# Ordering the shared weight-sum buffer between the first two trips of the seven-product gate/up FFN stage on VectorE

A Trainium2 kernel in raw Bass, reviewed for correctness before it was run.

## The reference

~~~python
import jax, jax.numpy as jnp
from jax import lax
import numpy as np
D_MODEL = 1024
BATCH = 1
SEQ = 1024
DEPTH = 1
SB_HEADS = 8
SB_HEAD_DIM = 64
SB_WIDTH = SB_HEADS * SB_HEAD_DIM
MLA_HEADS = 4
MLA_NOPE_DIM = 128
MLA_ROPE_DIM = 64
MLA_QK_DIM = MLA_NOPE_DIM + MLA_ROPE_DIM
MLA_V_DIM = 128
MLA_Q_RANK = 384
MLA_KV_RANK = 256
MLA_WIDTH = MLA_HEADS * MLA_V_DIM
MIX_WIDTH = SB_WIDTH + MLA_WIDTH
IN_PROJ_WIDTH = 3 * SB_WIDTH + MLA_Q_RANK + MLA_KV_RANK + MLA_ROPE_DIM
D_FF = -(-8 * D_MODEL // (3 * 256)) * 256
N_MOD = 6
BLOCK_Q = 128
ROPE_THETA = 10000.0
EPS = 1e-6
kernel_name = "hymba_sb_mla_adaln_layer"
def rms_norm(x, g):
    xf = x.astype(jnp.float32)
    y = xf * lax.rsqrt(jnp.mean(xf * xf, axis=-1, keepdims=True) + EPS)
    return (y * g.astype(jnp.float32)).astype(x.dtype)
def apply_rope(x, positions):
    half = x.shape[-1] // 2
    freqs = 1.0 / (ROPE_THETA ** (jnp.arange(half, dtype=jnp.float32) / half))
    ang = positions.astype(jnp.float32)[:, :, None, None] * freqs
    cos, sin = jnp.cos(ang), jnp.sin(ang)
    xf = x.astype(jnp.float32)
    x1, x2 = xf[..., :half], xf[..., half:]
    return jnp.concatenate([x1 * cos - x2 * sin, x2 * cos + x1 * sin], axis=-1).astype(x.dtype)
def stick_breaking_attention(q, k, v):
    S = q.shape[1]
    scale = SB_HEAD_DIM ** -0.5
    outs = []
    for i in range(S // BLOCK_Q):
        q0 = i * BLOCK_Q
        kend = q0 + BLOCK_Q
        z = jnp.einsum('bthd,bshd->bhts', q[:, q0:kend], k[:, :kend]).astype(jnp.float32) * scale
        t_idx = q0 + jnp.arange(BLOCK_Q)[:, None]
        s_idx = jnp.arange(kend)[None, :]
        strict = s_idx < t_idx
        log_beta = jax.nn.log_sigmoid(z)
        log_1m = jnp.where(strict, jax.nn.log_sigmoid(-z), 0.0)
        after = lax.cumsum(log_1m, axis=3, reverse=True) - log_1m
        w = jnp.where(strict, jnp.exp(log_beta + after), 0.0)
        outs.append(jnp.einsum('bhts,bshd->bthd', w.astype(v.dtype), v[:, :kend]))
    return jnp.concatenate(outs, axis=1)
def causal_softmax_attention(q, k, v):
    S = q.shape[1]
    scale = MLA_QK_DIM ** -0.5
    outs = []
    for i in range(S // BLOCK_Q):
        q0 = i * BLOCK_Q
        kend = q0 + BLOCK_Q
        s = jnp.einsum('bthd,bshd->bhts', q[:, q0:kend], k[:, :kend]).astype(jnp.float32) * scale
        causal = jnp.arange(kend)[None, :] <= (q0 + jnp.arange(BLOCK_Q))[:, None]
        p = jax.nn.softmax(jnp.where(causal, s, -jnp.inf), axis=-1)
        outs.append(jnp.einsum('bhts,bshd->bthd', p.astype(v.dtype), v[:, :kend]))
    return jnp.concatenate(outs, axis=1)
def setup_inputs(seed: int = 0) -> dict:
    key = jax.random.key(seed)
    ks = jax.random.split(key, 24)
    f32 = jnp.float32
    def w(k, shape, fan_in):
        return jax.random.normal(k, shape, f32) * (fan_in ** -0.5)
    def gain(k, n):
        return 1.0 + 0.01 * jax.random.normal(k, (DEPTH, n), f32)
    x = jax.random.normal(ks[0], (BATCH, SEQ, D_MODEL), f32)
    c = jax.random.normal(ks[1], (BATCH, D_MODEL), f32)
    offsets = jax.random.randint(ks[2], (BATCH, 1), 0, 512, dtype=jnp.int32)
    positions = offsets + jnp.arange(SEQ, dtype=jnp.int32)[None, :]
    return {
        "x": x,
        "c": c,
        "positions": positions,
        "w_ada": w(ks[3], (DEPTH, D_MODEL, N_MOD * D_MODEL), D_MODEL) * 0.5,
        "b_ada": 0.01 * jax.random.normal(ks[4], (DEPTH, N_MOD * D_MODEL), f32),
        "norm_attn": gain(ks[5], D_MODEL),
        "norm_ffn": gain(ks[6], D_MODEL),
        "w_in": w(ks[7], (DEPTH, D_MODEL, IN_PROJ_WIDTH), D_MODEL),
        "q_a_norm": gain(ks[8], MLA_Q_RANK),
        "w_q_up": w(ks[9], (DEPTH, MLA_Q_RANK, MLA_HEADS * MLA_QK_DIM), MLA_Q_RANK),
        "kv_a_norm": gain(ks[10], MLA_KV_RANK),
        "w_kv_up": w(ks[11], (DEPTH, MLA_KV_RANK, MLA_HEADS * (MLA_NOPE_DIM + MLA_V_DIM)), MLA_KV_RANK),
        "q_norm": gain(ks[12], MLA_QK_DIM),
        "k_nope_norm": gain(ks[13], MLA_NOPE_DIM),
        "k_rope_norm": gain(ks[14], MLA_ROPE_DIM),
        "out_norm_sb": gain(ks[15], SB_WIDTH),
        "out_norm_mla": gain(ks[16], MLA_WIDTH),
        "w_out": w(ks[17], (DEPTH, MIX_WIDTH, D_MODEL), MIX_WIDTH),
        "w_gate": w(ks[18], (DEPTH, D_MODEL, D_FF), D_MODEL),
        "w_up": w(ks[19], (DEPTH, D_MODEL, D_FF), D_MODEL),
        "w_down": w(ks[20], (DEPTH, D_FF, D_MODEL), D_FF),
    }
def reference(x, c, positions, w_ada, b_ada, norm_attn, norm_ffn, w_in, q_a_norm, w_q_up,
              kv_a_norm, w_kv_up, q_norm, k_nope_norm, k_rope_norm, out_norm_sb, out_norm_mla,
              w_out, w_gate, w_up, w_down):
    B, S, _ = x.shape
    for l in range(DEPTH):
        mod = jax.nn.silu(c) @ w_ada[l] + b_ada[l]
        shift1, scale1, gate1, shift2, scale2, gate2 = [m[:, None, :] for m in jnp.split(mod, N_MOD, axis=-1)]
        h = rms_norm(x, norm_attn[l]) * (1.0 + scale1) + shift1
        proj = h @ w_in[l]
        cuts = np.cumsum([SB_WIDTH, SB_WIDTH, SB_WIDTH, MLA_Q_RANK, MLA_KV_RANK]).tolist()
        q_sb, k_sb, v_sb, c_q, c_kv, k_rope = jnp.split(proj, cuts, axis=-1)
        q_sb = q_sb.reshape(B, S, SB_HEADS, SB_HEAD_DIM)
        k_sb = k_sb.reshape(B, S, SB_HEADS, SB_HEAD_DIM)
        v_sb = v_sb.reshape(B, S, SB_HEADS, SB_HEAD_DIM)
        o_sb = stick_breaking_attention(q_sb, k_sb, v_sb).reshape(B, S, SB_WIDTH)
        q = (rms_norm(c_q, q_a_norm[l]) @ w_q_up[l]).reshape(B, S, MLA_HEADS, MLA_QK_DIM)
        kv = (rms_norm(c_kv, kv_a_norm[l]) @ w_kv_up[l]).reshape(B, S, MLA_HEADS, MLA_NOPE_DIM + MLA_V_DIM)
        k_nope, v_mla = kv[..., :MLA_NOPE_DIM], kv[..., MLA_NOPE_DIM:]
        q = rms_norm(q, q_norm[l])
        k_nope = rms_norm(k_nope, k_nope_norm[l])
        k_rope = rms_norm(k_rope, k_rope_norm[l])[:, :, None, :]
        q = jnp.concatenate([q[..., :MLA_NOPE_DIM], apply_rope(q[..., MLA_NOPE_DIM:], positions)], axis=-1)
        k_rope = jnp.broadcast_to(apply_rope(k_rope, positions), (B, S, MLA_HEADS, MLA_ROPE_DIM))
        k = jnp.concatenate([k_nope, k_rope], axis=-1)
        o_mla = causal_softmax_attention(q, k, v_mla).reshape(B, S, MLA_WIDTH)
        mixed = jnp.concatenate([rms_norm(o_sb, out_norm_sb[l]), rms_norm(o_mla, out_norm_mla[l])], axis=-1)
        x = x + gate1 * (mixed @ w_out[l])
        h = rms_norm(x, norm_ffn[l]) * (1.0 + scale2) + shift2
        ffn = (jax.nn.silu(h @ w_gate[l]) * (h @ w_up[l])) @ w_down[l]
        x = x + gate2 * ffn
    return x
_drawn_inputs = setup_inputs
def setup_inputs(seed=0):
    import zlib
    import numpy as np
    out = dict(_drawn_inputs(seed))
    spreads = {}
    factors = {'b_ada': 3.931,
     'norm_attn': 8.0,
     'norm_ffn': 8.0,
     'q_a_norm': 8.0,
     'kv_a_norm': 8.0,
     'q_norm': 8.0,
     'k_nope_norm': 8.0,
     'k_rope_norm': 8.0,
     'out_norm_sb': 8.0,
     'out_norm_mla': 8.0}
    for name, (base, spread) in spreads.items():
        noise = np.random.default_rng([zlib.crc32(name.encode()), seed]).standard_normal(out[name].shape)
        drawn = base * np.exp(spread * noise) if base else spread * noise
        out[name] = __import__('jax').numpy.asarray(drawn.astype(out[name].dtype))
    for name, factor in factors.items():
        out[name] = (out[name] * factor).astype(out[name].dtype)
    return out
~~~

## The kernel before

This version failed with a data race:

~~~text
RaceCondition: Single-core race (core 0)
WRITE(ssum_207) without proper synchronization with prior op READ(ssum_207) which is DVE instruction #728, but this WRITE is only synchronized with DVE instructions through #726.
Prior Instruction I-4661 : DVE TensorTensor wait:S[g_h]>=2 out=[dt.float32r@slL1_216_set:[[512, 128], [1, 512]]] in=[dt.float32@ssum_207_set:[[2048, 128], [1, 512]], dt.float32r@slH1_209_set:[[512, 128], [1, 512]]] op=AluOpType.subtract  update:S[g_l]++1
Current Instruction I-4678 : DVE TensorTensor wait:S[sraw_in1]>=16 out=[dt.float32@ssum_207_set:[[2048, 128], [1, 512]]] in=[dt.float32@sraw1_206_set+1024:[[2048, 128], [1, 512]], dt.float32@sraw1_206_set+1536:[[2048, 128], [1, 512]]] op=AluOpType.add  update:S[g_s]++1
~~~

Parts that the change does not touch are left out, as marked.

~~~python
import numpy as np
from contextlib import ExitStack
import concourse.bass as bass
from concourse import mybir
F32 = mybir.dt.float32
F32R = mybir.dt.float32r
BF16 = mybir.dt.bfloat16
I32 = mybir.dt.int32
ALU = mybir.AluOpType
ACT = mybir.ActivationFunctionType
AX = mybir.AxisListType
P = 128
S = 1024
D = 1024
NT = S // P
KD = D // P
SBH, SBD = 8, 64
MH, NOPE, ROPE, VD = 4, 128, 64, 128
QK = NOPE + ROPE
QR, KVR = 384, 256
DFF = 2816
NF = DFF // P
EPS = 1e-6
HALF = ROPE // 2
NEG = -1e30
PRIME = 2
C_C, C_B, C_GA, C_GF, C_QA, C_KVA, C_KN = 0, 8, 56, 64, 72, 75, 77
C_ON = 78
NCOL = 86
R_Q, R_KR, R_FREQ = 0, QK, QK + ROPE
NROW = R_FREQ + HALF
W_COLS = [1536, 1664, 1792, 1920, 2048, 2112] + [128 * t for t in range(8)]
N_T = len(W_COLS)
N_V = 4
V_COL = 1024
N_IN = N_T + 2 * N_V
N_UP = 5
N_OUT = KD
H_OUT = N_IN
H_GU = H_OUT + N_OUT
N_STD = 2
NSU = NF - N_STD
NQ = 7
Q_S2, Q_S1, Q_G1, Q_S3, Q_G2, Q_U2, Q_S4 = range(NQ)
B_U2, B_E, B_A, B_C, B_D = range(5)
Q_BANK = [B_U2, B_E, B_A, B_C, B_A, B_D, B_E]
O_BANK = [5, 6, 7, B_U2, B_C, B_A, B_D, B_E]
UP_RAW = [N_T + 5, N_T + 7, N_T + 9, N_T + 11, N_T + 12]
WIN_RAW = [r for r in range(N_IN + N_UP) if r not in UP_RAW]
# ... lines 50 to 69 left out
UNITS = [(e, i) for e in range(2) for i in ORDER0]
NU = len(UNITS)
LAG = 3
NM, NS = MH // 2 * NU, SBH // 2 * NU
WARM = 40
BLOCKS = [NT - i for _, i in UNITS]
# ... lines 76 to 78 left out
SPLIT_AT = {(0, 2): ("q", 0, 1), (0, 4): ("k", 0, 1), (0, 9): ("r", 1, 0), (0, 10): ("q", 1, 0), (0, 12): ("k", 1, 0),
            (1, 1): ("q", 1, 1), (1, 3): ("k", 1, 1), (1, 10): ("stick q", 0, 0), (1, 12): ("stick k", 0, 0)}
SPLIT_ORDER = [("r", 0, 0), ("q", 0, 0), ("k", 0, 0)] * 2 + list(SPLIT_AT.values())
SB_Q, SB_K, SB_OUT = 4, 6, 11
HEAD_DMAS = 5
OUT_GROUP = 4
SINGLE0 = SBH * NT // OUT_GROUP - NT // OUT_GROUP
MLA_GROUPS = [(1, c) for c in range(4)] + [(0, c) for c in range(4)]
MLA_BANK = [1, 3, 5, 1, 3, 0, 2, 1]
STICK_GROUPS = [(0, c) for c in range(4)] + [(1, c) for c in range(4)]
STICK_BANK = [3, 0, 2, 1]
def build(nc, xT, cols_d, rows_d, pos_d, ada1_d, ada2_d, win_d, qup_d, kvup_d, wout_d, gu_d, down_d, x2_d, t_d, out_d):
# ... lines 91 to 128 left out
    WH = [at(f"WH{s}", [P, D], F32R, 10 + 8 * s) for s in range(2)]
    WL = [at(f"WL{s}", [P, D], F32R, 14 + 8 * s) for s in range(2)]
# ... lines 131 to 147 left out
    UQH = at("UQH", [P, 3, MH * QK], F32R, 106)
    UQL = at("UQL", [P, 3, MH * QK], F32R, 115)
    UKH = at("UKH", [P, 2, D], F32R, 124)
    UKL = at("UKL", [P, 2, D], F32R, 132)
    LH = [at(f"LH{s}", [P, 5, P], F32R, 10 + 2.5 * s) for s in range(2)]
    LL = [at(f"LL{s}", [P, 5, P], F32R, 15 + 2.5 * s) for s in range(2)]
# ... lines 154 to 158 left out
    QN = at("QN", [P, MH, S], F32, 142)
    KN = at("KN", [P, MH, S], F32, 158)
    VM = at("VM", [P, NT, MH * VD], F32, 174)
    QRK = at("QRK", [P, 3, S], F32, 190)
    VS = at("VS", [P, NT, SBH * SBD], F32, 66)
    pm = [at(f"pm{s}", [P, S], F32, 10 + 4 * s) for s in range(2)]
    pmT = [at(f"pmT{s}", [P, S], F32, 18 + 4 * s) for s in range(2)]
    KRH = [at("KRH0", [P, S], F32R, 98), at("KRH1", [P, S], F32R, 26)]
    KRL = [at("KRL0", [P, S], F32R, 102), at("KRL1", [P, S], F32R, 30)]
# ... lines 168 to 203 left out
    ssum = at("ssum", [P, 4, 512], F32, 118)
    slH = [at(f"slH{q}", [P, 512], F32R, 90 + 4 * q) for q in range(NQ)]
    slL = [at(f"slL{q}", [P, 512], F32R, 92 + 4 * q) for q in range(NQ)]
    s1 = at("s1", [P, 512], F32, 10)
    u2 = at("u2", [P, 512], F32, 12)
# ... lines 209 to 218 left out
    TH = [at(f"TH{s}", [P, 512], F32R, kb) for s, kb in enumerate((134, 62))]
    TL = [at(f"TL{s}", [P, 512], F32R, kb) for s, kb in enumerate((136, 64))]
# ... lines 221 to 223 left out
    ps = ctx.enter_context(nc.psum_tensor("ps", [P, 8, 512], F32))
    def pair(b, n=S):
        return ps[:, b:b + 2, :].rearrange("p b n -> p (b n)")[:, 0:n]
    names = """small_in pool_const trig_args trig_done silu_c_done x_sq x_add x_turned stat_ms stat_r stat_diag stat_bc silu_zero ada_part acc1_done mod1_mm a1_done
# ... lines 228 to 232 left out
        n_sq n_ms n_r n_scaled n_mm n_h n_l o_sq o_ms o_r o_scaled o_mm mix_h mix_l x2_in sqa_zero sqa_done x2_done x2_half half_mm x2_sq x2_spill r2_mm xn2_done h2H_done
        h2L_done h2f_done silu_done t_done x_s x_h x_l g_s g_h g_l g_mm g_s1 g_c g_silu g_t
        d_h d_l th_done tl_done d_tile d_mm xres_in y_done y_out""".split()
    sem = {n: ctx.enter_context(nc.semaphore(n)) for n in names}
    ada1_in = [ctx.enter_context(nc.semaphore(f"ada1_in{k}")) for k in range(KD // 2)]
    xin_in = [ctx.enter_context(nc.semaphore(f"xin_in{k}")) for k in range(4)]
    sraw_in = [ctx.enter_context(nc.semaphore(f"sraw_in{k}")) for k in range(2)]
    d_in = [ctx.enter_context(nc.semaphore(f"d_in{k}")) for k in range(2)]
    t_out = [ctx.enter_context(nc.semaphore(f"t_out{k}")) for k in range(2)]
    traw_in = [ctx.enter_context(nc.semaphore(f"traw_in{k}")) for k in range(2)]
    head_in = [ctx.enter_context(nc.semaphore(f"head_in{e}")) for e in range(2)]
    raw_in = [ctx.enter_context(nc.semaphore(f"raw_in{k}")) for k in range(2)]
# ... lines 245 to 249 left out
    EARLY, LATE = slice(P, S), slice(0, P)
# ... lines 251 to 270 left out
    SEGMENTS = [(0, 1), (2, 2), (6, 1), (8, 1), (10, 1), (12, 1)]
# ... lines 272 to 282 left out
    def _(sp):
# ... lines 284 to 349 left out
        def load_pair(u):
            f = N_STD + u
            if u >= 2:
                sp.wait_ge(sem["g_l"], NQ * (u - 2) + Q_U2 + 1)
            sp.dma_start(sraw[u % 2][:].rearrange("p g k n -> p g (k n)"), gu_d[2 * f:2 * f + 2].rearrange("g p n -> p g n")).then_inc(sraw_in[u % 2], 16)
        def store_t(f):
# ... lines 356 to 372 left out
        def load_down(d):
            hf, f = d // NF, d % NF
            if d == 0:
                sp.wait_ge(sem["g_l"], NQ * (NSU - 1))
            elif d == 1:
                sp.wait_ge(sem["g_mm"], NQ * (NSU - 1) + Q_S1 + 1)
            else:
                sp.wait_ge(sem["d_l"], d - 1)
            sp.dma_start(draw[d % 2][:], down_d[f]).then_inc(d_in[d % 2], 16)
            if d < 2:
                if d == 1:
                    sp.wait_ge(sem["g_mm"], NQ * (NSU - 1) + Q_G1 + 1)
                sp.wait_ge(t_out[d % 2], 16)
            else:
# ... lines 387 to 396 left out
    def _(pool):
# ... lines 398 to 466 left out
        for hf in range(2):
            if hf == 0:
                pool.wait_ge(sem["g_mm"], NQ * NSU)
                pool.wait_ge(sem["x2_spill"], 16)
            else:
# ... lines 472 to 478 left out
    def _(act):
        for n in ("in_evac", "lh_done", "q_sq", "k_sq", "kv_free", "k_scaled", "t_act", "m_exp", "m_ta", "s_nb", "s_b", "s_ta", "silu_done"):
            act.sem_inc(sem[n], PRIME)
        A = nc.scalar.activation
# ... lines 483 to 779 left out
        act.wait_ge(sem["x_s"], 4)
        for q in range(NQ):
            slot_high(0, q)
        act.wait_ge(sem["x_l"], 3)
# ... lines 784 to 787 left out
        def down_split(d):
            if d == 0:
                act.wait_ge(sem["g_l"], NQ * NSU)
            elif d == 1:
                act.wait_ge(sem["g_mm"], NQ * (NSU - 1) + Q_S1 + 1)
            else:
                act.wait_ge(sem["d_tile"], d - 1)
# ... lines 795 to 798 left out
        for u in range(NSU):
            for q in range(NQ):
                act.wait_ge(sem["g_mm"], NQ * u + q + 1)
                if q == Q_G1:
                    if u:
# ... lines 804 to 824 left out
    def _(dve):
        for n in ("q_free", "kr_free", "work_done", "t_dve", "m_max", "m_nm", "m_tv", "m_o", "s_scan", "s_wd", "s_o", "t_done", "ll_done", "x2_done", "sqa_done"):
            dve.sem_inc(sem[n], PRIME)
        V = nc.vector
# ... lines 829 to 1054 left out
        def stick_k(p):
            dve.wait_ge(sem["s_h"], 2 * p + 2)
            V.tensor_tensor(pairKL[:], qkT[:, 4 + p, :], pairKH[:], ALU.subtract).then_inc(sem["s_l"], 1)
        def maxima(done, recips):
            return min(done, NM) + recips + PRIME
        def mla_finish(u):
            p, k = divmod(u, NU)
            e, qt = UNITS[k]
            dve.wait_ge(sem["m_av"], after(u))
            V.reciprocal(rden[:, k:k + 1], den[:, k:k + 1]).then_inc(sem["m_max"], 1)
            dve.wait_ge(sem["m_max"], maxima(u + 4, u + 1))
            V.tensor_scalar(o_mla[:, qt, (2 * p + e) * VD:(2 * p + e + 1) * VD], ps[:, 6 + k % 2, 0:VD], rden[:, k:k + 1], None, ALU.mult).then_inc(sem["m_o"], 1)
        def mla_step(u):
            p, v = divmod(u, NU)
            n = BLOCKS[v] * P
            dve.wait_ge(sem["m_qk"], after(u))
            V.reduce_max(mx[:, v:v + 1], pair(2 * (v % 2), n), axis=AX.X).then_inc(sem["m_max"], 1)
            dve.wait_ge(sem["m_max"], maxima(u + 1, max(0, u - 3)))
            V.tensor_scalar(nmx[:, v:v + 1], mx[:, v:v + 1], -(QK ** -0.5), None, ALU.mult).then_inc(sem["m_nm"], 1)
            if u >= 2:
                mla_copy((u - 2) // NU, (u - 2) % NU)
            if u >= 3:
                mla_finish(u - 3)
            if u == 0:
                first_split(3, LATE)
                rope_key_low(0, 2, LATE)
            if u == 1:
                rope_key_low(1, 3, slice(0, S))
            if (p, v) in SPLIT_AT:
                next_split(*SPLIT_AT[p, v])
        def stick_output(u):
            i, k = divmod(u, NU)
            bank, c = stick_out(i, k)
            if last_head(i, k):
                dve.wait_ge(sem["s_av"], after(u))
                V.tensor_copy(stick_heads(ORDER1[k - NT])[:, (SBH - 1) * SBD:], ps[:, bank, 0:SBD]).then_inc(sem["s_o"], 1)
            elif k % OUT_GROUP == OUT_GROUP - 1:
                w = OUT_GROUP
                dve.wait_ge(sem["s_av"], after(u))
                h, v = divmod(u, NT)
                V.tensor_copy(o_sb[:, v + 1 - w:v + 1, h * SBD:(h + 1) * SBD], by_heads(ps[:, bank, c + SBD - w * SBD:c + SBD])).then_inc(sem["s_o"], 1)
        def stick_step(u):
            i, v = divmod(u, NU)
            last = i == SBH // 2 - 1
            n = stick_blocks(i, v) * P
            dve.wait_ge(sem["s_nb"], after(u))
            dve.wait_ge(sem["s_wd"], after(u - 2))
            V.tensor_tensor_scan(left[v % 2][:, 1:n], omb[v % 2][:, 0:n - 1], omb[v % 2][:, 0:n - 1], 1.0, ALU.mult, ALU.bypass).then_inc(sem["s_scan"], 1)
            if u < 2:
                mla_copy(MH // 2 - 1, NU - 2 + u)
            dve.wait_ge(sem["s_b"], after(u))
            dve.wait_ge(sem["s_scan"], after(u))
            V.tensor_tensor(beta[v % 2][:, 0:n], beta[v % 2][:, 0:n], left[v % 2][:, 0:n], ALU.mult).then_inc(sem["s_wd"], 1)
            if u < 3:
                mla_finish(NM - 3 + u)
            else:
                stick_output(u - 3)
            if v == SB_Q and not last:
                stick_q(i + 1)
            if v == SB_K and not last:
                stick_k(i + 1)
            if last and SB_OUT <= v < SB_OUT + 2:
                wsplit(H_OUT + v - SB_OUT, H_OUT + v - SB_OUT)
            if i == SBH // 2 - 2 and v == NT + 2:
                dve.wait_ge(sem["n_sq"], NT)
                V.tensor_scalar(nms[:], nss[:], 1.0 / 512, EPS, ALU.mult, ALU.add).then_inc(sem["n_ms"], 1)
            if last and v >= NU - 2:
                mla_low(v - NU + 2)
        def mla_low(g):
            hf, c = MLA_GROUPS[g]
            dve.wait_ge(sem["n_h"], g + 1)
            V.scalar_tensor_tensor(mixL[4 + c][:, half(hf)], ps[:, MLA_BANK[g], :], cols[:, C_ON + 4 + c:C_ON + 5 + c], mixH[4 + c][:, half(hf)],
                                   ALU.mult, ALU.subtract).then_inc(sem["n_l"], 1)
        def stick_mean_squares(hf):
            dve.wait_ge(sem["o_sq"], 4 * hf + 4)
            t = slice(4 * hf, 4 * hf + 4)
            V.tensor_scalar(oms[:, t], oss[:, t], 1.0 / 512, EPS, ALU.mult, ALU.add).then_inc(sem["o_ms"], 1)
        def stick_low(g):
            hf, c = STICK_GROUPS[g]
            dve.wait_ge(sem["mix_h"], g + 1)
            V.scalar_tensor_tensor(mixL[c][:, half(hf)], ps[:, STICK_BANK[c], :], cols[:, C_ON + c:C_ON + c + 1], mixH[c][:, half(hf)],
                                   ALU.mult, ALU.subtract).then_inc(sem["mix_l"], 1)
        for u in range(NM):
            mla_step(u)
        dve.wait_ge(sem["left_one"], 2)
        for u in range(NS):
            stick_step(u)
        stick_output(NS - 3)
        mla_low(2)
        stick_output(NS - 2)
        mla_low(3)
        stick_output(NS - 1)
        stick_mean_squares(0)
        for g in range(4, 8):
            mla_low(g)
        stick_mean_squares(1)
        for g in range(4):
            stick_low(g)
        dve.wait_ge(sem["o_r"], 2)
        for tt in range(4, NT):
            V.tensor_scalar(stick_heads(tt), stick_heads(tt), ors[:, tt:tt + 1], None, ALU.mult).then_inc(sem["o_scaled"], 1)
        for g in range(4, 8):
            stick_low(g)
        dve.wait_ge(sem["x2_in"], 16)
        dve.wait_ge(sem["sqa_zero"], 1)
        def out_tile(t, par, b):
            if par:
                wsplit(H_OUT + t + 1, H_OUT + par + 1)
            dve.wait_ge(sem["pe_tile"], after(H_OUT + t))
            xt = one(x2[:, bass.ds(t, 1), :])
            V.scalar_tensor_tensor(xt, pair(b), mod2[:, bass.ds(t, 1)], xt, ALU.mult, ALU.add).then_inc(sem["x2_done"], 1)
            dve.wait_ge(sem["x2_sq"], t + 1)
            dve.wait_ge(sem["sqa_done"], after(t - 1))
            V.tensor_tensor(sqa[:], sqa[:], sq2[par % 2][:], ALU.add).then_inc(sem["sqa_done"], 1)
        out_tile(0, 0, 4)
        out_tile(1, 1, 6)
        def out_pair(i):
            for u in range(2):
                out_tile(2 + 2 * i + u, 2 + u, 2 * u)
        repeat(dve, N_OUT // 2 - 2, out_pair)
        wsplit(H_OUT + N_OUT - 1, H_OUT + N_OUT - 1)
        def half_residual(k):
            hf, u = k // 2, k % 2
            if hf == 0:
                dve.wait_ge(sem["half_mm"], u + 1)
            else:
                dve.wait_ge(sem["pe_tile"], after(H_OUT + N_OUT - 2 + u))
            t = slice(512 * hf, 512 * hf + 512)
            xt = x2[:, KD - 2 + u, t]
            V.scalar_tensor_tensor(xt, ps[:, 2 * u + hf, :], mod2[:, KD - 2 + u:KD - 1 + u], xt, ALU.mult, ALU.add).then_inc(sem["x2_half"], 1)
        def half_add(k):
            t = slice(512 * (k // 2), 512 * (k // 2) + 512)
            dve.wait_ge(sem["x2_sq"], N_OUT - 2 + k + 1)
            dve.wait_ge(sem["sqa_done"], after(N_OUT - 3 + k))
            V.tensor_tensor(sqa[:, t], sqa[:, t], sq2[k % 2][:, t], ALU.add).then_inc(sem["sqa_done"], 1)
        def modulate_half(n):
            if n < 2 * KD:
                hf, j = n // KD, n % KD
                if j == 0:
                    dve.wait_ge(sem["stat_bc"], 5 + hf)
                V.scalar_tensor_tensor(h2f[:, j, 512 * hf:512 * hf + 512], x2[:, j, 512 * hf:512 * hf + 512], a2[:, j:j + 1], ps[:, 6 + hf, :], ALU.mult, ALU.mult).then_inc(sem["xn2_done"], 1)
            if n >= 1:
                hf, j = (n - 1) // KD, (n - 1) % KD
                t = slice(512 * hf, 512 * hf + 512)
                dve.wait_ge(sem["h2H_done"], n)
                V.scalar_tensor_tensor(h2L[:, j, t], h2f[:, j, t], mod2[:, 8 + j:9 + j], h2H[:, j, t], ALU.add, ALU.subtract).then_inc(sem["h2L_done"], 1)
        def half_means(hf):
            dve.wait_ge(sem["r2_mm"], hf + 1)
            t = slice(4 * hf, 4 * hf + 4)
            ch(V.reduce_sum(rss[:, t], ps[:, 4 + hf, :].rearrange("p (t n) -> p t n", t=4), axis=AX.X))
            ch.sync()
            V.tensor_scalar(ms[:, 3, t], rss[:, t], 1.0 / D, EPS, ALU.mult, ALU.add).then_inc(sem["stat_ms"], 1)
        half_residual(0)
        half_add(0)
        half_residual(1)
        half_add(1)
        half_means(0)
        half_residual(2)
        half_add(2)
        diagonals(3, 3, diag2, 0, 4)
        wsplit(H_GU, H_GU)
        for n in range(2 * KD + 1):
            if n == 3:
                half_residual(3)
                half_add(3)
            if n == 4:
                wsplit(H_GU + 1, H_GU + 1)
            if n == 5:
                half_means(1)
            if n == 7:
                diagonals(4, 3, diag2, 4, NT)
            modulate_half(n)
        wsplit(H_GU + 2, H_GU + 2)
        dve.wait_ge(sem["x2_spill"], 16)
        def block_of(kh, hf):
            return h2f[:, 4 * kh:4 * kh + 4, 512 * hf:512 * hf + 512]
        def std_gate(f):
            dve.wait_ge(sem["silu_done"], after(f))
            dve.wait_ge(sem["pe_tile"], after(H_GU + 2 * f + 1))
            V.tensor_tensor(gs[f][:], pair(4 * f + 2), gs[f][:], ALU.mult).then_inc(sem["t_done"], 1)
        dve.wait_ge(sem["h2f_done"], 2 * KD)
        V.tensor_tensor(tA[:], block_of(0, 1), block_of(0, 0), ALU.subtract).then_inc(sem["x_s"], 1)
        dve.wait_ge(sem["x_s"], 1)
        V.tensor_tensor(tB[:], block_of(1, 1), tA[:], ALU.subtract).then_inc(sem["x_s"], 1)
        dve.wait_ge(sem["x_h"], 1)
        V.tensor_tensor(t1L[:], tA[:], t1H[:], ALU.subtract).then_inc(sem["x_l"], 1)
        std_gate(0)
        dve.wait_ge(sem["x_s"], 2)
        dve.wait_ge(sem["x_l"], 1)
        V.tensor_tensor(tA[:], block_of(1, 0), tB[:], ALU.subtract).then_inc(sem["x_s"], 1)
        wsplit(H_GU + 3, H_GU + 3)
        dve.wait_ge(sem["x_h"], 2)
        V.tensor_tensor(t2L[:], tB[:], t2H[:], ALU.subtract).then_inc(sem["x_l"], 1)
        dve.wait_ge(sem["x_l"], 2)
        V.tensor_tensor(tB[:], block_of(1, 1), block_of(0, 1), ALU.subtract).then_inc(sem["x_s"], 1)
        dve.wait_ge(sem["x_h"], 3)
        dve.wait_ge(t_out[0], 16)
        V.tensor_tensor(t4L[:], tA[:], t4H[:], ALU.subtract).then_inc(sem["x_l"], 1)
        def weight_sums(u):
            w = sraw[u % 2]
            dve.wait_ge(sraw_in[u % 2], 16 * (u // 2 + 1))
            V.tensor_tensor(ssum[:, 0, :], w[:, 1, 0, :], w[:, 1, 1, :], ALU.add).then_inc(sem["g_s"], 1)
            V.tensor_tensor(ssum[:, 2, :], w[:, 0, 0, :], w[:, 1, 0, :], ALU.subtract).then_inc(sem["g_s"], 1)
            dve.wait_ge(sem["g_s"], 4 * u + 1)
            V.tensor_tensor(ssum[:, 1, :], ssum[:, 0, :], w[:, 0, 0, :], ALU.subtract).then_inc(sem["g_s"], 1)
            dve.wait_ge(sem["g_s"], 4 * u + 3)
            V.tensor_tensor(ssum[:, 3, :], w[:, 0, 1, :], ssum[:, 1, :], ALU.subtract).then_inc(sem["g_s"], 1)
        def slot_low(u, q):
            if u < NSU:
                dve.wait_ge(sem["g_h"], NQ * u + q + 1)
                V.tensor_tensor(slL[q][:], operand(u, q), slH[q][:], ALU.subtract).then_inc(sem["g_l"], 1)
        def combine(dst, src, bank):
            V.tensor_tensor(dst[:], ps[:, bank, :], src[:], ALU.add).then_inc(sem["g_c"], 1)
        dve.wait_ge(sem["x_s"], 4)
        weight_sums(0)
        for q in range(NQ):
            slot_low(0, q)
        std_gate(1)
        dve.wait_ge(sem["x_h"], 4)
        V.tensor_tensor(h2L[:, 0:4, 512:S], tB[:], h2H[:, 0:4, 512:S], ALU.subtract).then_inc(sem["x_l"], 1)
        def finish_t(u):
            dve.wait_ge(sem["g_silu"], 2 * u + 2)
            V.tensor_tensor(tst[u % 2][:, 512:S], c22[:], sg2[:], ALU.mult).then_inc(sem["g_t"], 1)
        def down_split(d):
            dve.wait_ge(sem["th_done"], d + 1)
            V.tensor_tensor(TL[d % 2][:], traw[d % 2][:], TH[d % 2][:], ALU.subtract).then_inc(sem["tl_done"], 1)
            dve.wait_ge(sem["d_h"], d + 1)
            V.tensor_tensor(dWL[d % 2][:], draw[d % 2][:], dWH[d % 2][:], ALU.subtract).then_inc(sem["d_l"], 1)
        for u in range(NSU):
            if u + 1 < NSU:
                weight_sums(u + 1)
            if u:
                finish_t(u - 1)
            slot_low(u + 1, Q_S2)
            slot_low(u + 1, Q_S1)
            dve.wait_ge(sem["g_s1"], u + 1)
            combine(u2, s1, B_U2)
            slot_low(u + 1, Q_G1)
            dve.wait_ge(sem["g_c"], 5 * u + 1)
            dve.wait_ge(sem["g_mm"], NQ * u + Q_S3 + 1)
            combine(u3, u2, B_C)
            slot_low(u + 1, Q_S3)
            dve.wait_ge(sem["g_c"], 5 * u + 2)
            combine(c22, u3, B_E)
            slot_low(u + 1, Q_G2)
            dve.wait_ge(sem["g_mm"], NQ * u + Q_U2 + 1)
            combine(c21, u3, B_D)
            slot_low(u + 1, Q_U2)
            dve.wait_ge(sem["g_c"], 5 * u + 4)
            dve.wait_ge(sem["g_silu"], 2 * u + 1)
            if u >= 2:
                dve.wait_ge(t_out[u % 2], 16 * (u // 2 + N_STD // 2))
            V.tensor_tensor(tst[u % 2][:, 0:512], c21[:], sg1[:], ALU.mult).then_inc(sem["g_t"], 1)
            if u == NSU - 1:
                down_split(0)
            dve.wait_ge(sem["g_mm"], NQ * u + Q_S4 + 1)
            combine(c12, u2, B_E)
            slot_low(u + 1, Q_S4)
        finish_t(NSU - 1)
        def result(hf, o):
            if o < KD - 1:
                dve.wait_ge(sem["d_mm"], hf * (KD - 1) + o + 1)
            else:
                dve.wait_ge(sem["d_tile"], (hf + 1) * NF)
            V.scalar_tensor_tensor(yst[:, o, :], ps[:, O_BANK[o], :], mod2[:, 24 + o:25 + o], xres[:, o, :], ALU.mult, ALU.add).then_inc(sem["y_done"], 1)
        for d in range(1, NF + 1):
            down_split(d)
        dve.wait_ge(sem["xres_in"], 16)
        for o in range(KD):
            if o == 4:
                down_split(NF + 1)
            result(0, o)
        for d in range(NF + 2, 2 * NF):
            down_split(d)
        dve.wait_ge(sem["xres_in"], 32)
        dve.wait_ge(sem["y_out"], 16 * KD)
        for o in range(KD):
            result(1, o)
    @block.tensor
    def _(pe):
        for n in ("pe_tile", "q_mm", "kv_mm", "tr_done", "m_qk", "m_tr", "m_av", "s_qk", "s_tr", "s_av"):
            pe.sem_inc(sem[n], PRIME)
        mm = nc.tensor.matmul
        def three(out, lh, ll, rh, rl, first, last):
            mm(out, lh, rh, start=first, stop=False)
            mm(out, lh, rl, start=False, stop=False)
            return mm(out, ll, rh, start=False, stop=last)
        def proj_tile(h, par, b, XH, XL):
            pe.wait_ge(sem["split_l"], h + (raw_index(par) - par) + 1)
            s = par % 2
            for j in range(KD):
                for k, (l, r) in enumerate(((WH, XH), (WH, XL), (WL, XH))):
                    for hf in range(2):
                        last = mm(ps[:, b + hf, :], l[s][:, j * P:(j + 1) * P], cut(r, j, half(hf)),
                                  start=(j == 0 and k == 0), stop=(j == KD - 1 and k == 2))
            last.then_inc(sem["pe_tile"], 1)
        def half_chunk(s, b, hf, j, XH, XL, first=0, last=KD - 1):
            w, t = slice(j * P, (j + 1) * P), half(hf)
            return three(ps[:, b + hf, :], WH[s][:, w], WL[s][:, w], cut(XH, j, t), cut(XL, j, t), j == first, j == last)
        def broadcast(k, diag, b, halves=(0, 1)):
            pe.wait_ge(sem["stat_diag"], k + 2)
            for hf in halves:
                ins = mm(ps[:, b + hf, :], ones[:], diag[:, 4 * hf:4 * hf + 4, :].rearrange("p t n -> p (t n)"), start=True, stop=True)
            ins.then_inc(sem["stat_bc"], 1)
        pe.wait_ge(sem["pool_const"], 10)
        pe.wait_ge(sem["x_add"], KD - 1)
        for tt in range(NT):
            last = nc.tensor.transpose(ps[:, 4 + tt // 4, tt % 4 * P:(tt % 4 + 1) * P], sqs[:, tt * P:(tt + 1) * P], ident[:])
        last.then_inc(sem["x_turned"], 1)
        def mod1_rows(g):
            if g == 0:
                pe.wait_ge(sem["stat_ms"], 1)
                pe.wait_ge(sem["silu_c_done"], 2)
            if g >= 2:
                pe.wait_ge(sem["a1_done"], g - 1)
            pe.wait_ge(ada1_in[g], 16)
            for k in range(KD):
                c = k % 4
                last = mm(ps[32 * c:32 * c + 32, 4 + g % 2, :], silu_w[:, k, :], ada1[:, g, k, :], start=(k < 4), stop=(k >= 4))
            last.then_inc(sem["ada_part"], 1)
        def mod1_columns(g):
            pe.wait_ge(sem["acc1_done"], g + 1)
            for m in range(4):
                last = mm(ps[:, 4 + g % 2, m:m + 1], acc1[g % 2][:, m * P:(m + 1) * P], ones[:, 0:1], start=True, stop=True)
            last.then_inc(sem["mod1_mm"], 1)
        for _ in range(WARM):
            mm(ps[:, 0, 0:P], identb[:], identb[:], start=True, stop=True)
        mod1_rows(0)
        for hf in range(2):
            pe.wait_ge(sem["stat_diag"], hf + 1)
            mm(ps[:, 6 + hf, :], ones[:], diag1[:, 4 * hf:4 * hf + 4, :].rearrange("p t n -> p (t n)"), start=True, stop=True).then_inc(sem["stat_bc"], 1)
        mod1_columns(0)
        def in_pair(t0, i):
            for u in range(2):
                t = t0 + 2 * i + u
                pe.wait_ge(sem["in_evac"], after(t - 2))
                proj_tile(t, t0 + u, 2 * u, hH, hL)
        pe.wait_ge(sem["split_l"], 2)
        for n in range(KD + LAG):
            if n < KD:
                w = slice(n * P, (n + 1) * P)
                pe.wait_ge(sem["hH_done"], n + 1)
                for k, l in enumerate((WH, WL)):
                    for hf in range(2):
                        mm(ps[:, hf, :], l[0][:, w], hH[:, n, 512 * hf:512 * hf + 512], start=(n == 0 and k == 0), stop=False)
            if n % 2 == 0 and n // 2 + 1 < KD // 2:
                mod1_rows(n // 2 + 1)
            if n >= LAG:
                for hf in range(2):
                    last = half_chunk(1, 2, hf, n - LAG, hH, hL)
            if n % 2 == 0 and n // 2 + 1 < KD // 2:
                mod1_columns(n // 2 + 1)
            if n < KD:
                pe.wait_ge(sem["hL_done"], n + 1)
                for hf in range(2):
                    last = mm(ps[:, hf, :], WH[0][:, w], hL[:, n, 512 * hf:512 * hf + 512], start=False, stop=(n == KD - 1))
                if n == KD - 1:
                    last.then_inc(sem["pe_tile"], 1)
        last.then_inc(sem["pe_tile"], 1)
        repeat(pe, 2, lambda i: in_pair(2, i))
        in_pair(6, 0)
        def low_sums(k):
            pe.wait_ge(sem["low_add"], 2 + k)
            for tt in range(NT):
                last = nc.tensor.transpose(ps[:, 6 - 2 * k + tt // 4, tt % 4 * P:(tt % 4 + 1) * P], sql[k][:, tt * P:(tt + 1) * P], ident[:])
            last.then_inc(sem["low_mm"], 1)
        in_pair(8, 0)
        low_sums(0)
        in_pair(10, 0)
        low_sums(1)
        in_pair(12, 0)
        broadcast(1, diagl[0], 4)
        broadcast(2, diagl[1], 6)
        def value_slot(n):
            h, half_pass, c = N_T + n, n // N_V, n % N_V
            pe.wait_ge(sem["split_l"], raw_index(h) + 1)
            for b in range(4):
                t = 4 * half_pass + b
                if n == 0 and b % 2 == 0:
                    pe.wait_ge(sem["in_evac"], after(N_T - 2 + b // 2))
                if n == N_V:
                    pe.wait_ge(sem["v_odd" if b % 2 else "v_even"], b // 2 + 1)
                x = slice(t * P, t * P + P)
                for u in range(2):
                    j, w = 2 * c + u, half(u)
                    last = three(ps[:, b, :], hH[:, j, x], hL[:, j, x], WH[h % 2][:, w], WL[h % 2][:, w], j == 0, j == KD - 1)
                if c == N_V - 1 and b < 3:
                    last.then_inc(sem["v_mm"], 1)
            last.then_inc(sem["pe_tile"], 1)
        for n in range(N_V):
            value_slot(n)
        pe.wait_ge(sem["ada_acc"], KD + 1)
        pe.wait_ge(sem["low_done"], 5)
        def mod2_turn(g):
            if g >= 4:
                pe.wait_ge(sem["mod2_sum"], g - 3)
            for m in range(4):
                last = nc.tensor.transpose(ps[:, 4 + g % 4, m * P:(m + 1) * P], acc2[:, (4 * g + m) * P:(4 * g + m + 1) * P], ident[:])
            last.then_inc(sem["mod2_mm"], 1)
        for u in range(2):
            for g in range(4 * u, 4 * u + 4):
# ... lines 1456 to 1583 left out
        MLA_TURNS = {-4: (0, 1), -3: (2,), -2: (3,)}
# ... lines 1585 to 1739 left out
        for u in range(NSU):
            pe.wait_ge(sem["g_l"], NQ * u + Q_S2 + 1)
            if u:
                pe.wait_ge(sem["g_c"], 5 * (u - 1) + 1)
            else:
                pe.wait_ge(sem["x_l"], 2)
            product(u, Q_S2)
            pe.wait_ge(sem["g_l"], NQ * u + Q_S1 + 1)
            if u:
                pe.wait_ge(sem["g_c"], 5 * (u - 1) + 5)
            product(u, Q_S1)
            pe.wait_ge(sem["g_l"], NQ * u + Q_G1 + 1)
            if u:
                pe.wait_ge(sem["g_silu"], 2 * (u - 1) + 1)
            product(u, Q_G1)
            pe.wait_ge(sem["g_l"], NQ * u + Q_S3 + 1)
            if u:
                pe.wait_ge(sem["g_c"], 5 * (u - 1) + 2)
            else:
                pe.wait_ge(sem["x_l"], 4)
            product(u, Q_S3)
            pe.wait_ge(sem["g_l"], NQ * u + Q_G2 + 1)
            pe.wait_ge(sem["g_s1"], u + 1)
            product(u, Q_G2)
            pe.wait_ge(sem["g_l"], NQ * u + Q_U2 + 1)
            if u:
                pe.wait_ge(sem["g_c"], 5 * (u - 1) + 4)
            else:
                pe.wait_ge(sem["silu_done"], after(1))
            product(u, Q_U2)
            pe.wait_ge(sem["g_l"], NQ * u + Q_S4 + 1)
            pe.wait_ge(sem["g_c"], 5 * u + 3)
            product(u, Q_S4)
# ... lines 1773 to 1793 left out
def kernel(**inputs):
# ... lines 1795 to 1820 left out
    aps = {k: nc.dram_tensor(k, v.shape, mybir.dt.from_np(v.dtype), kind="ExternalInput").ap() for k, v in arrays.items()}
    x2_d = nc.dram_tensor("x2_spill_d", (KD, P, S), F32, kind="Internal").ap()
    t = nc.dram_tensor("t_spill_d", (NF, P, S), F32, kind="Internal").ap()
    out = nc.dram_tensor("out", (KD, P, S), F32, kind="ExternalOutput").ap()
# ... lines 1825 to 1829 left out
~~~

## The change

The FFN gate and up projections of 20 of the 22 tiles use a seven-product Winograd scheme. VectorE forms four weight sums per tile in the single buffer `ssum`, and ScalarE and VectorE then split each operand into high and low float32r parts. The change orders the second tile's sums behind the first tile's seven low-part subtractions by having VectorE wait on its own `g_l` count. Later tiles get no new wait, since the combine steps between trips and the `g_s` waits inside `weight_sums` already provide that order.

~~~diff
--- before.py
+++ after.py
@@ -1251,8 +1251,10 @@
         dve.wait_ge(t_out[0], 16)
         V.tensor_tensor(t4L[:], tA[:], t4H[:], ALU.subtract).then_inc(sem["x_l"], 1)
         def weight_sums(u):
             w = sraw[u % 2]
+            if u == 1:
+                dve.wait_ge(sem["g_l"], NQ)
             dve.wait_ge(sraw_in[u % 2], 16 * (u // 2 + 1))
             V.tensor_tensor(ssum[:, 0, :], w[:, 1, 0, :], w[:, 1, 1, :], ALU.add).then_inc(sem["g_s"], 1)
             V.tensor_tensor(ssum[:, 2, :], w[:, 0, 0, :], w[:, 1, 0, :], ALU.subtract).then_inc(sem["g_s"], 1)
             dve.wait_ge(sem["g_s"], 4 * u + 1)
~~~

## The check

The check is the build for the chip, then a run in the instruction-level simulator with its race detector on. The run must end, and the outputs must be finite and agree with the reference within bounds. The ways it can end:

A. it passes
B. a data race: two accesses to the same memory (SBUF, PSUM or DRAM) that nothing orders, a PSUM bank conflict among them
C. a semaphore race: a wait that different increments can meet, or an increment or clear that is not ordered with a wait and can change what the wait sees
D. deadlock or hang: instructions wait on each other for ever, whether the build finds the cycle, the simulator stops, or the run times out
E. NaN or inf turns up in an output or on the way
F. wrong values: finite, but they differ from the reference by more than the check allows
G. a read of memory that was never written or still holds another tile's data, or an access out of bounds
H. the build refuses the kernel: no space, an operand or instruction that the hardware rules do not allow, or a check of the builder such as low-precision accumulation
I. the chip stops the program with an error

## The review, before the run

**Reported race.** `weight_sums(0)` is DVE #723 to #726 and `slot_low(0, 0..6)` is #727 to #733, so #728 is `slot_low(0, Q_S1)` reading `ssum[:, 0]`. The `g_h` waits proved order only through #726, because ScalarE depended on `g_s`. The Trainium skill's VectorE page says program order alone does not make a dependency on one engine safe, so a semaphore is needed.

**New wait.** `g_l` is not in the primed list, and only `slot_low` increments it, once per call. `dve.wait_ge(sem["g_l"], NQ)` therefore means #733 has finished, which covers the reads of all four `ssum` rows. The seven increments precede the wait in DVE order and depend on `g_h` up to 7, which ScalarE issues before its main loop. No cycle and no second source of increments is added.

**Trips without the wait (`weight_sums(v+1)`, v ≥ 1).** Each row is checked against `slot_low(v, q)`, issued in trip v-1.
- `ssum[0]`: `slot_low(v, Q_S1)` precedes `combine(u2)`, and DVE then waits `g_c >= 5(v-1)+1`. Safe.
- `ssum[2]`: `slot_low(v, Q_S3)` precedes `combine(c21)`, and DVE waits `g_c >= 5(v-1)+4` before `tst`. Safe.
- `ssum[1]`: written after `g_s >= 4(v+1)+1`, which follows every older DVE instruction. Safe.
- `ssum[3]`: its reader `slot_low(v, Q_S4)` is the last instruction of trip v-1, after every `g_c` wait. The write comes after `g_s >= 4(v+1)+3`, so it is ordered too.
- ScalarE's reads of `ssum`: the last `slot_low` of the tile waited `g_h >= 7v+7`. Safe.

So only u = 1 lacked an edge.

**Other DVE reuse in the loop.**
- `u2`: last read by `combine(c12)` of the previous trip. `finish_t(u-1)` waits `g_silu`, which ScalarE raises only after reading `c12`. This also covers the last trip, which has no `weight_sums`.
- `u3`, `c21`: ordered by the `g_c` waits.
- `c22`: read by `finish_t(u-1)`, then rewritten after `g_c >= 5u+2`. Safe.
- `tst`: `16 * (u // 2 + N_STD // 2)` equals one standard store plus u//2 earlier stores on that parity. Counts match.
- `slL[q]`: rewritten after `g_h`. ScalarE's visible `g_mm` wait puts that after the previous product, which itself waited on `g_l`.
- `sraw`: `load_pair(u)` waits `g_l >= 7(u-2)+6`. The raw operands are G1, G2 and U2, so U2 is the last reader. Safe.

**PSUM banks.**
- S2 waits for the `u2` combine, S1 for `c12`, G1 for the first silu, S3 for `u3` and U2 for `c21`, all of the previous trip.
- G2 waits for `g_s1`, and S4 waits for `c22` through `g_c >= 5u+3`, before adding to an occupied bank.
- DVE reads banks 0, 1, 3 and 4. ScalarE's direct reads should be of bank 2 only.
- For u = 0, `x_l >= 2` follows `std_gate(0)`, which frees banks 0 to 3. `silu_done` frees bank 4.

**Algebra.** S1 to S4, T1 to T3 and the negated T4 give C11 = P1+P2, C12 = P1+P6+P5+P3, C21 = P1+P6+P7+(negated P4) and C22 = P1+P6+P7+P5. These match the combines. The high/low three-product matmul keeps precision close to fp32.

**Progress.** `weight_sums(u+1)` needs a load gated by `slot_low(u-1, Q_U2)`. `finish_t(u-1)` needs only `c12` from the previous trip. `down_split(0)` in the last trip needs `g_l = 140`, complete at the end of trip 18.

**Least trust.** The omitted ScalarE and SP loop bodies: the `s1` and `sg1` reuse waits, the order of `store_t` against `load_pair` and `load_down`, and the first use of the loop's scratch tiles over old weight buffers. The earlier run stopped at the first `ssum` write of `weight_sums(1)`, so the DVE code after it has not been exercised by that run. Every visible wait is consistent with a correct body there.

Chances: A 0.70, B 0.14, C 0.02, D 0.05, E 0.01, F 0.05, G 0.02, H 0.005, I 0.005.

Forecast: A.

## The result

The version passed the check. It also gave the right result on a Trainium2 chip.

## Why

**What the failed run fixes.** The report pairs a read of `ssum` by DVE #728 with the next write to it, and says the write is synchronised only through #726. In the code, `weight_sums(0)` issues four instructions and seven calls of `slot_low(0, q)` follow. The report's `slL1` output marks #728 as the q = 1 call. Counting back gives #723 to #726 for the four sums and #727 to #733 for the seven subtractions. The writer waits on `sraw_in1` >= 16, so it is the first instruction of `weight_sums(1)`.

**Why the added wait closes it.** Only `slot_low` increments `g_l` in the printed code, once per call with `u < NSU`, and `g_l` is not in the printed priming lists. `dve.wait_ge(sem["g_l"], NQ)` is met at 7, which is the q = 6 call, #733. The wait stands ahead of the first write to `ssum` in `weight_sums(1)`. The change is this wait alone, and with it the check passes. The pair of runs therefore decides that the missing edge was the cause of the reported failure.

**Why later trips need none.** In trip v-1 of the main loop, `slot_low(v, Q_S1)` comes before `combine(u2, s1, B_U2)`. The wait `5 * u + 1` on `g_c` is met by that combine, so row 0 is free before trip v. `slot_low(v, Q_S3)` comes before `combine(c21, u3, B_D)`, and the wait `5 * u + 4` covers row 2. `weight_sums` writes row 1 after the wait `4 * u + 1` on `g_s` and row 3 after `4 * u + 3`. Both are met by sums of the same call, which stand after every older VectorE instruction. The prologue's seven subtractions have no such `g_c` waits behind them, which makes u = 1 the special case. The pass agrees: the detector found no race in the later trips.

The row of each operand, apart from row 0 for `Q_S1`, follows from the names and the algebra, because the body of `operand` is not printed.

**Why it does not hang.** The seven `slot_low(0, q)` calls stand before the wait in VectorE's order. Their own `g_h` waits are fed by the loop `slot_high(0, q)`, which stands before ScalarE's main loop.

**Slips that would have broken it (not run).**
- A threshold of 2 would cover the q = 0 and q = 1 reads but not q = 3. The row 2 write precedes any `g_s` wait in the call, so it could race with the `Q_S3` subtraction.
- A threshold of `2 * NQ` would hang. The wait for 14 stands before every `slot_low(1, q)` in VectorE's order, and only seven increments precede it.
- Placing the wait after the first `V.tensor_tensor` would leave the reported pair unordered.

**PSUM and values.** G1 and G2 share bank 2 and S1 and S4 share bank 1. PE waits on `g_s1` before `product(u, Q_G2)` and on `5 * u + 3` of `g_c` before `product(u, Q_S4)`. The first is meant to let `s1` be copied out and the second to let `c22` be formed before more is added. The pass and the correct chip result are consistent with this.

**What is not settled.** No run shows the smallest sufficient threshold, or what the old kernel would have computed on a chip. The pass covers the omitted ScalarE and SP bodies as a whole, but gives no reason for each wait in them.

## On a chip

A simulator pass does not by itself settle timing on hardware, and one correct run on trn2 does not show that each wait was needed there. The Trainium skill's VectorE page measures stale read-after-write results between consecutive instructions of that engine without a semaphore; the race here was a write after a read, and nothing shown measures that case on a chip.

## The review in hindsight

The forecast was right. The deciding step was the row-by-row check ending in "So only u = 1 lacked an edge". It placed the readers of rows 0 and 2 before a particular combine with a matching `g_c` wait, and ordered the writes of rows 1 and 3 by the `g_s` waits, which showed why one conditional wait is enough for `ssum`. The instruction count from #723 to #733 tied the report to the right call.

There are two real flaws. The review rests the need for a semaphore on the skill's VectorE page, but that page's measurement is of read-after-write, while the report shows a write after a read. The race report itself was the sufficient ground. The review also states flatly that ScalarE raises `g_silu` "only after reading `c12`". The printed lines only suggest this, through the wait `2 * u + 2` in `finish_t` and the use of `sg2`. In the last trip, where no `weight_sums` runs, the review rests the reuse of `u2` on that assumption; PE's printed wait `5 * (u - 1) + 5` on `g_c` before `product(u, Q_S1)` points to a second path, through `g_s1`.

## What to carry to other kernels

When a loop is peeled so that its first operands are prepared in a prologue, check the first trip's buffer reuse separately, because the waits that order later trips may sit in a loop body the prologue never ran. Read the instruction number after "through" in a race report against a count of instructions, and choose the new threshold so that it covers every reader of the buffer, not only the one reported. For a wait on an engine's own counter, confirm that all the needed increments stand before it in that engine's code.
